# A change to a kernel

A Trainium2 kernel in Tile. Each change is traced through the code before it is run; then its result is given, and at the end why.

## The inputs

From the reference program:

~~~python
D_MODEL = 1024
BATCH = 1
SEQ = 1024
DEPTH = 1
DEC_BATCH = 8
DEC_SEQ = 8
PAST_LEN = 8192
PAGE_SIZE = 128
N_MIXERS = 4
G = D_MODEL // N_MIXERS
N_BLOCKS = 10
D_IN = N_BLOCKS * G
SC_WIDTH = 3
POOL_WINDOWS = (2, 4, 8, 16)
N_POOL = len(POOL_WINDOWS)
POOL_CH = G // N_POOL
POOL_BUF = max(POOL_WINDOWS) - 1
HGRN_HEADS = 4
HGRN_DK = G // HGRN_HEADS
HGRN_DV = G // HGRN_HEADS
HGRN_CHUNK = 64
CONF_WIDTH = 31
D_FF = -(-8 * D_MODEL // (3 * 256)) * 256
EPS = 1e-6
F_MIN = 1e-20
kernel_name = 'hybrid_shortconv_pool_hgrn2_conformer_step'
_drawn_inputs = setup_inputs
def setup_inputs(seed: int = 0) -> dict:
    key = jax.random.key(seed)
    ks = jax.random.split(key, 32)
    def nrm(k, shape, s):
        return jax.random.normal(k, shape, jnp.float32) * s
    def gain(k, shape):
        return 1.0 + 0.05 * jax.random.normal(k, shape, jnp.float32)
    return {
        'x_prompt': nrm(ks[0], (BATCH, SEQ, D_MODEL), 1.0),
        'x_sample': nrm(ks[1], (DEC_BATCH, DEC_SEQ, D_MODEL), 1.0),
        'state_conv': nrm(ks[2], (DEC_BATCH, DEPTH, SC_WIDTH - 1, G), 1.0),
        'state_pool': nrm(ks[3], (DEC_BATCH, DEPTH, POOL_BUF, G), 1.0),
        'state_hgrn': nrm(ks[4], (DEC_BATCH, DEPTH, HGRN_HEADS, HGRN_DK, HGRN_DV), 0.5),
        'state_conf': nrm(ks[5], (DEC_BATCH, DEPTH, CONF_WIDTH - 1, G), 0.5),
        'norm_mix_pre': gain(ks[6], (DEPTH, D_MODEL)),
        'norm_mix_post': gain(ks[7], (DEPTH, D_MODEL)),
        'w_in': nrm(ks[8], (DEPTH, D_MODEL, D_IN), D_MODEL ** -0.5),
        'conv_w': nrm(ks[9], (DEPTH, SC_WIDTH, G), SC_WIDTH ** -0.5),
        'pool_w': nrm(ks[10], (DEPTH, N_POOL, POOL_CH, POOL_CH), POOL_CH ** -0.5),
        'pool_scale': gain(ks[11], (DEPTH, G)),
        'hgrn_lb': nrm(ks[12], (DEPTH, G), 0.5),
        'hgrn_norm': gain(ks[13], (DEPTH, G)),
        'conf_dw': nrm(ks[14], (DEPTH, CONF_WIDTH, G), CONF_WIDTH ** -0.5),
        'conf_b': nrm(ks[15], (DEPTH, G), 0.02),
        'conf_ln_g': gain(ks[16], (DEPTH, G)),
        'conf_ln_b': nrm(ks[17], (DEPTH, G), 0.02),
        'w_out': nrm(ks[18], (DEPTH, N_MIXERS * G, D_MODEL), (N_MIXERS * G) ** -0.5),
        'norm_ffn_pre': gain(ks[19], (DEPTH, D_MODEL)),
        'norm_ffn_post': gain(ks[20], (DEPTH, D_MODEL)),
        'w_gate': nrm(ks[21], (DEPTH, D_MODEL, D_FF), D_MODEL ** -0.5),
        'w_up': nrm(ks[22], (DEPTH, D_MODEL, D_FF), D_MODEL ** -0.5),
        'w_down': nrm(ks[23], (DEPTH, D_FF, D_MODEL), D_FF ** -0.5),
    }
def setup_inputs(seed=0):
    import zlib
    import numpy as np
    out = dict(_drawn_inputs(seed))
    spreads = {}
    factors = {'hgrn_norm': 3.449, 'conf_b': 4.77, 'conf_ln_g': 2.777, 'conf_ln_b': 8.0}
    for name, (base, spread) in spreads.items():
        noise = np.random.default_rng([zlib.crc32(name.encode()), seed]).standard_normal(out[name].shape)
        drawn = base * np.exp(spread * noise) if base else spread * noise
        out[name] = __import__('jax').numpy.asarray(drawn.astype(out[name].dtype))
    for name, factor in factors.items():
        out[name] = (out[name] * factor).astype(out[name].dtype)
    return out
~~~

## The kernel

This version passes the check below. Parts that the changes do not touch are left out, as marked.

~~~python
from contextlib import ExitStack
from itertools import islice
import numpy as np
import concourse.bass as bass
import concourse.tile as tile
from concourse import mybir
F32 = mybir.dt.float32
F32R = mybir.dt.float32r
I32 = mybir.dt.int32
U32 = mybir.dt.uint32
AF = mybir.ActivationFunctionType
ALU = mybir.AluOpType
AX = mybir.AxisListType
PSUM = bass.MemoryType.PSUM
P = 128
SEQ = 1024
NB, TB = 8, 8
NT = SEQ + NB * TB
D = 1024
KT = D // P
G = 256
NF = 22
EPS = 1e-6
F_MIN = 1e-20
CH = [(0, 256), (256, 384), (640, 448)]
NG = SEQ // P
GRP = [(i * P, P) for i in range(NG)] + [(SEQ, NB * TB)]
GO = [i * P for i in range(NG)] + [NT - P]
PW = 272
NPAIR = 8
HG = [range(16, 19), range(19, 22)]
DC = [(0, 448), (448, 384), (832, 256)]
PIECES = (0, 544, 272, 816)
BIG = float(2.0 ** 33)
MAGIC = 0x5F3759DF
_PAR = [("g_mix", 8), ("g_mixpost", 8), ("g_ffn", 8), ("g_ffnpost", 8), ("conv_w", 6), ("pool_scale", 2),
# ... lines 37 to 41 left out
NPAR = _o
C_ID, C_HO, C_INV, C_SEL, C_IC, C_BM = 0, 128, 130, 132, 134, 166
NCON = 174
def body(ctx, tc, xT, win, wout, wgu, wdn, par, con, msk, poolw, s_conv, s_pool, s_hgrn, s_conf,
         yT, o_conv_p, o_pool_p, o_hgrn_p, o_conf_p, o_conv_s, o_pool_s, o_hgrn_s, o_conf_s, hd, hx):
    nc = tc.nc
    V, S, PE, GP, SY = nc.vector, nc.scalar, nc.tensor, nc.gpsimd, nc.sync
    cnt = [0]
    def T(pool, shape, tag, dt=F32, bufs=None):
        cnt[0] += 1
        kw = {} if bufs is None else {"bufs": bufs}
        return pool.tile(shape, dt, tag=tag, name=f"{tag}_{cnt[0]}", **kw)
    def TT(out, a, b, op=ALU.mult, eng=None):
        (eng or V).tensor_tensor(out, a, b, op)
    def TS(out, a, s1, s2, op0=ALU.mult, op1=ALU.add, eng=None):
        (eng or V).tensor_scalar(out=out, in0=a, scalar1=s1, scalar2=s2, op0=op0, op1=op1)
    def STT(out, a, s, b, op0=ALU.mult, op1=ALU.add, eng=None):
        (eng or V).scalar_tensor_tensor(out=out, in0=a, scalar=s, in1=b, op0=op0, op1=op1)
    def f32(ap):
        return ap.bitcast(F32)
    ph1, ph12 = ExitStack(), ExitStack()
    const = ctx.enter_context(tc.tile_pool(name="const", bufs=1, side="right"))
    xp = ctx.enter_context(tc.tile_pool(name="xp", bufs=1, side="right"))
    wp = ctx.enter_context(tc.tile_pool(name="wp", bufs=4, reuse_waits="tile"))
    mp = ph1.enter_context(tc.tile_pool(name="mp", bufs=1))
    yp = ph1.enter_context(tc.tile_pool(name="yp", bufs=1))
# ... lines 68 to 73 left out
    def pc(name, i):
        return prm[:, PCOL[name] + i:PCOL[name] + i + 1]
# ... lines 76 to 79 left out
    XH = [T(xp, [P, NT], f"xh{k}", F32R) for k in range(KT)]
    XL = [T(xp, [P, NT], f"xl{k}", F32R) for k in range(KT)]
    def rsqrt_steps(src, shape, scale, tag):
        def t(i, dt=F32):
            return T(const, shape, f"rs_{tag}{i}", dt)
# ... lines 85 to 97 left out
    def rsqrt(*args):
        for y in rsqrt_steps(*args):
            pass
        return y
    def rsqrt_pow(src, shape, scale, tag):
        m, y = T(const, shape, f"rs_{tag}m"), T(const, shape, f"rs_{tag}y")
        TS(m, src, scale, EPS)
        GP.tensor_tensor(y, m, mhalf[:, :1].to_broadcast(shape), ALU.pow)
        return y
    def load_w(src, kt=4):
        raw = T(wp, [P, 4 * P], "raw").rearrange("p (k c) -> p k c", c=P)
        SY.dma_start(raw, src)
        return raw
    def split_w(raw, hl):
        S.copy(hl[:, 0], raw)
        TT(hl[:, 1], raw, f32(hl[:, 0]), ALU.subtract)
    def mm_part(ps, hls, k, c):
        hl, kk, (o, n) = hls[k // 4], k % 4, CH[c]
        for wi, X in ((0, XH), (0, XL), (1, XH)):
            PE.matmul(ps[c][:, :n], hl[:, wi, kk], X[k][:, o:o + n], start=k == 0 and wi == 0 and X is XH,
                      stop=k == KT - 1 and wi == 1)
    mmp = ph12.enter_context(tc.tile_pool(name="mm", bufs=6, space=PSUM))
    smp = ph12.enter_context(tc.tile_pool(name="sm", bufs=2, space=PSUM))
    def sm():
        return T(smp, [P, 512], "sm")
    def mm3():
        return [T(mmp, [P, 512], "mm") for _ in CH]
    def ht(n=NT):
        return T(mp, [P, 16 + SEQ + NB * 24], "h", bufs=6)[:, :n]
    def zt(shape=None):
        return T(mp, shape or [P, NT], "z", bufs=2)
    def ut(n):
        return T(mp, [P, n], "u", bufs=2)
    ys = [T(yp, [P, NT], f"y{k}") for k in range(KT)]
    e = T(const, [P, 2], "lbe")
    mx = T(const, [P, 2], "lbm")
    V.tensor_copy(mx, prm[:, PCOL["lb"]:PCOL["lb"] + 2])
    TT(e, prm[:, PCOL["lb"]:PCOL["lb"] + 2], mx, ALU.subtract)
    S.activation(e, e, AF.Exp)
    V.reciprocal(mx, e)
    TT(e, e, mx)
    low = T(const, [P, 2], "low")
    oml = T(const, [P, 2], "oml")
    TT(low, e, e, ALU.subtract)
    TS(oml, low, -1.0, 1.0)
    def bcast(ps, col, n, off=0):
        PE.transpose(ps[:, off:off + n], col[:n].to_broadcast([n, P]), ident[:n, :n])
    wraw, wq = {}, {}
    def load_unit(n):
        wraw[n] = [load_w(win[n][:, h * 4:h * 4 + 4]) for h in range(2)]
    def prep_unit(n):
        if n not in wraw:
            load_unit(n)
        wq[n] = []
        for raw in wraw.pop(n):
            hl = T(wp, [P, 2, 4 * P], "wop", F32R).rearrange("p w (k c) -> p w k c", c=P)
            split_w(raw, hl)
            wq[n].append(hl)
    UNITS = (12, 10, 8, 18, 16, 13, 19, 11, 9, 17, 4, 2, 6, 0, 5, 3, 7, 1, 14, 15)
    U0, U1, U2, U3 = UNITS[:4]
    def load_half(n, h):
        wraw.setdefault(n, []).append(load_w(win[n][:, h * 4:h * 4 + 4]))
    def load_x(k, *cols):
        for o, n in cols or [(0, NT)]:
            SY.dma_start(ys[k][:, o:o + n], xT[k * P:(k + 1) * P, o:o + n])
    load_half(U0, 0)
    load_x(0, CH[0], (CH[1][0], NT - CH[1][0]))
    load_x(1)
    load_half(U0, 1)
    load_x(2)
    load_half(U1, 0)
    load_x(3)
    SY.dma_start(cst, con)
    load_x(4)
    load_half(U1, 1)
    for k in range(5, KT):
        load_x(k)
    load_unit(U2)
    SY.dma_start(taps, par[:, NPAR:])
    def split_x(k, scale, parts):
        for o, n in parts:
            if scale is None:
                S.copy(XH[k][:, o:o + n], ys[k][:, o:o + n])
                TT(XL[k][:, o:o + n], ys[k][:, o:o + n], f32(XH[k][:, o:o + n]), ALU.subtract)
            else:
                S.activation(XH[k][:, o:o + n], ys[k][:, o:o + n], AF.Copy, scale=scale)
                STT(XL[k][:, o:o + n], ys[k][:, o:o + n], scale, f32(XH[k][:, o:o + n]), ALU.mult, ALU.subtract)
    def mm_unit(n, *ks):
        for k in ks:
            for c in range(len(CH)):
                mm_part(pu[n], wq[n], k, c)
    def banks():
        return [T(mmp, [P, 512], "mm") for _ in CH]
    def prep_half(n, h):
        hl = T(wp, [P, 2, 4 * P], "wop", F32R).rearrange("p w (k c) -> p w k c", c=P)
        split_w(wraw[n][h], hl)
        wq.setdefault(n, []).append(hl)
    pu = {}
    HF, HQ, zv = {}, {}, []
    with tc.manual_schedule(engines={mybir.EngineType.Activation, mybir.EngineType.DVE, mybir.EngineType.PE}):
        sq = {}
        pu[U0], pu[U1] = banks(), banks()
        def square(k):
            sq[k] = ht(NT)
            S.activation(sq[k], ys[k], AF.Square)
            if k:
                TT(sq[0], sq[0], sq[k], ALU.add)
        prep_half(U0, 0)
        for k in range(KT):
            split_x(k, pc("g_mix", k), CH if k == 0 else [(0, NT)])
            if k == 1:
                prep_half(U0, 1)
            if k in (2, 5):
                prep_half(U1, k // 5)
            if k >= 1:
                square(k - 1)
            mm_unit(U0, k)
            if k >= 3:
                mm_unit(U1, k - 3)
        square(KT - 1)
        zv.append(zt())
        for c, (o, n) in enumerate(CH):
            S.copy(zv[0][:, o:o + n], pu[U0][c][:, :n])
        st = sm()
        V.memset(st[64:, 8:9], 1.0)
        for i, (go, gn) in enumerate(GRP):
            PE.matmul(st[:gn, i:i + 1], sq[0][:, go:go + gn], ones[:, :1], start=True, stop=True, skip_group_check=True)
        mm_unit(U1, 5)
        for r0 in rsqrt_steps(st[:, :9], [P, 9], 1.0 / D, "x"):
            pass
        prep_half(U2, 0)
        prep_half(U2, 1)
        load_unit(U3)
        mm_unit(U1, 6)
        pu[U2] = banks()
        rb0 = ht(NT)
        for c, (o, n) in enumerate(CH):
            ps = sm()
            for i, (go, gn) in enumerate(GRP):
                if o <= go < o + n:
                    bcast(ps, r0[:, i:i + 1], gn, go - o)
            S.copy(rb0[:, o:o + n], ps[:, :n])
            if c == 1:
                mm_unit(U1, 7)
        mm_unit(U2, *range(KT))
        def scale_x(k):
            if k >= 6:
                S.activation(XH[k], ys[k], AF.Copy, scale=pc("g_mix", k))
            else:
                STT(ys[k], ys[k], pc("g_mix", k), rb0, ALU.mult, ALU.mult)
                S.copy(XH[k], ys[k])
        def low_x(k):
            if k >= 6:
                STT(XL[k], ys[k], pc("g_mix", k), f32(XH[k]), ALU.mult, ALU.subtract)
            else:
                TT(XL[k], ys[k], f32(XH[k]), ALU.subtract)
        def evac_r(n):
            t = ht()
            for c, (o, w) in enumerate(CH):
                TT(t[:, o:o + w], pu[n][c][:, :w], rb0[:, o:o + w])
            return t
        for k in (6, 7):
            TT(ys[k], ys[k], rb0, eng=GP)
        for k in range(KT):
            scale_x(k)
            if k >= 1:
                low_x(k - 1)
            if k in (1, 2):
                prep_half(U3, k - 1)
            if k == 3:
                HF[0] = evac_r(U1)
            if k == 6:
                HQ[0] = evac_r(U2)
        low_x(KT - 1)
        S.activation(HF[0], HF[0], AF.Sigmoid)
        S.activation(HQ[0], HQ[0], AF.Silu)
    MM = 0.1135
    first, crit, bulk, due = [], [], [], []
    state = {"budget": 0.0, "tiny": 0}
    def fill(work, blocked):
        for g in list(work):
            if g not in blocked:
                try:
                    cost = next(g)
                except StopIteration:
                    next(w for w in (first, crit, bulk) if g in w).remove(g)
                    continue
                if cost is not None:
                    return cost
                blocked.append(g)
        return None
    def hook(budget):
        state["budget"] += budget
        for cost, fn in due:
            fn()
            state["budget"] -= cost
        due.clear()
        blocked = []
        while state["budget"] > 0:
            cost = fill(first + crit, blocked)
            if cost is None:
                cost = fill(bulk, blocked)
                if cost is None:
                    break
            elif cost < 0:
                state["tiny"] += 1
                if state["tiny"] % 3 == 0:
                    cost -= fill(bulk, blocked) or 0.0
            state["budget"] -= abs(cost)
        state["budget"] = min(state["budget"], 0.0)
    def drive(products):
        for n in products:
            hook(n * MM)
    def until(ready):
        for _ in range(10000):
            if ready():
                return
            hook(1.0)
        raise RuntimeError("no progress")
    free = {"h": 4, "z": 1, "u": 2, "sm": 2, "mm": 6, "v": 1, "attn": 1}
    def take(**want):
        while any(free[r] < n for r, n in want.items()):
            yield None
        give(**{r: -n for r, n in want.items()})
    def give(**got):
        for r, n in got.items():
            free[r] += n
    def pe(cost):
        state["budget"] += cost
    def chain(*gens):
        for g in gens:
            yield from g
    def run(gen):
        for _ in gen:
            pass
    done = set()
    def after(name):
        while name not in done:
            yield None
    def wait(n=1):
        for _ in range(n):
            yield None
    SP = 3
    def stats_rstd(sq, scale, tag, rhs=None, w=1):
        yield from take(sm=1)
        st = sm()
        for i, go in enumerate(GO):
            PE.matmul(st[:, i * w:(i + 1) * w], sq[:, go:go + P], ones[:, :1] if rhs is None else rhs,
                      start=True, stop=True, skip_group_check=True)
            pe(0.22)
            if i % SP == SP - 1:
                yield None
        yield from wait(1)
        held = True
        for r in rsqrt_steps(st[:, :9 * w], [P, 9 * w], scale, tag):
            if held:
                give(sm=1)
                held = False
            yield -0.2
        yield from wait(1)
        return r
    mk = T(mp, [P, P + 3 * 64], "mk", U32)
    SY.dma_start(mk, msk)
    MSK = {1: mk[:, 0:P], 4: mk[:, P:P + 64], 8: mk[:, P + 64:P + 128], 16: mk[:, P + 128:P + 192]}
    pw = T(mp, [P, 2, P], "pw")
    SY.dma_start(pw, poolw)
    attn = T(mp, [P, NG + 1, 2, P], "attn")
    GP.memset(attn, 0.0)
    qz = [T(mp, [P, 2, 256], f"qz{i}") for i in range(2)]
    for t in qz:
        GP.memset(t, 0.0)
    sbd = [T(mp, [P, P], f"sbd{i}") for i in range(3)]
    for t in sbd:
        GP.memset(t, 0.0)
    def pchunks(ps):
        return [((o, min(n, SEQ - o)), ps[c][:, :min(n, SEQ - o)]) for c, (o, n) in enumerate(CH)]
    def sample(ps):
        o, n = CH[-1]
        return ps[-1][:, SEQ - o:n].rearrange("p (b t) -> p b t", t=8)
    def evac(ps, out, func=AF.Copy):
        for c, (o, n) in enumerate(CH):
            S.activation(out[:, o:o + n], ps[c][:, :n], func)
    LW = 1
    sg, uu = {}, {}
    US = 30 + SEQ
    OFF = 10
    def d_gate(j, ps):
        yield from take(z=1)
        sg[j] = zt()
        evac(ps, sg[j], AF.Sigmoid)
        give(mm=3)
    def d_val(j, ps):
        yield from take(u=1)
# ... lines 391 to 402 left out
        TT(us[:, :, 30:38], sample(ps), g[:, SEQ:].rearrange("p (b t) -> p b t", t=8))
        give(mm=3, z=1)
        SY.dma_start(o_conf_p[j], u[:, SEQ:US])
        SY.dma_start(o_conf_s[j], us[:, :, 8:38])
# ... lines 407 to 449 left out
        give(u=1)
# ... lines 451 to 454 left out
        yield from take(h=2)
# ... lines 456 to 473 left out
        give(h=2)
# ... lines 475 to 490 left out
    def a_u(j, ps):
        yield from take(z=1)
        zu[j] = zt()
        evac(ps, zu[j])
        give(mm=3)
    def a_c(j, ps):
        yield from after(("acc", 0))
        while j not in zu:
            yield from wait(LW)
        yield from take(u=1)
# ... lines 501 to 509 left out
        TT(cs[:, :, 2:10], sample(ps), z[:, SEQ:].rearrange("p (b t) -> p b t", t=8))
        give(mm=3, z=1)
        SY.dma_start(o_conv_p[j], cu[:, SEQ:SEQ + 2])
        SY.dma_start(o_conv_s[j], cs[:, :, 8:10])
# ... lines 514 to 525 left out
        give(u=1)
        done.add(("conv a", j))
    def a_b(j, ps):
        yield from after(("conv a", j))
        for c, (o, n) in enumerate(CH):
            TT(ys[j][:, o:o + n], ps[c][:, :n], ys[j][:, o:o + n])
            yield 0.5
        give(mm=3)
        done.add(("y", j))
    BW = 16 + SEQ + NB * 24
    def b_p(j, ps):
        yield from take(u=1)
# ... lines 538 to 544 left out
        S.copy(s[:, :, 16:24], sample(ps))
        give(mm=3)
        SY.dma_start(o_pool_p[j], p[:, SEQ + 1:SEQ + 16])
        SY.dma_start(o_pool_s[j], s[:, :, 9:24])
        bulk.insert(0, b_pool(j, p, s))
    def b_pool(j, p, s):
        yield from after(("acc", j))
        yield from wait(2 * LW)
        yield from take(h=2)
# ... lines 554 to 557 left out
        tiles = [ht(BW) for _ in range(2)]
        for i in range(steps):
            nxt = tiles[i % 2]
            lo = 2 * sh - 1
            if i < steps - 1:
                TT(nxt[:, lo:], cur[:, lo:], cur[:, lo - sh:BW - sh], ALU.add)
            else:
                STT(nxt[:, lo:], cur[:, lo - sh:BW - sh], sel, cur[:, lo:])
            cur, sh = nxt, 2 * sh
            yield 1.4
        pool = tiles[steps % 2][:, :NT]
# ... lines 569 to 575 left out
        give(u=1, h=1)
# ... lines 577 to 586 left out
        give(h=1)
        done.add(("y", 2 + j))
    HV = {}
    def c_f(j, ps):
        yield from take(h=1)
        f = ht()
        evac(ps, f, AF.Sigmoid)
        give(mm=3)
        HF[j] = f
    def c_q(j, ps):
        yield from take(h=1)
        q = ht()
        evac(ps, q, AF.Silu)
        give(mm=3)
        HQ[j] = q
        crit.append(hgrn(j))
    def c_v(j, ps):
        if ps is None:
            z = zv[0]
        else:
            yield from take(z=1)
            z = zt()
            evac(ps, z)
            give(mm=3)
        yield from wait(2 * LW)
        yield from take(v=1)
# ... lines 613 to 629 left out
        give(z=1)
        HV[j] = v
        done.add(("v", j))
    HEADS = (slice(0, 64), slice(64, 128))
    def hgrn(j):
# ... lines 635 to 637 left out
        yield from take(h=1)
# ... lines 639 to 646 left out
        for hf, (o, n) in enumerate(((0, 512), (512, NT - 512))):
# ... lines 648 to 660 left out
            yield 1.1
            STT(bv[:, :, 0], kh[:, :, 0], 1.0 / BIG, fh[:, :, 1], ALU.mult, ALU.mult)
            TS(bv[:, :, 1], kh[:, :, 1], 1.0 / BIG, 0.0)
            STT(bv[:, :, 3], bv[:, :, 3], 1.0 / BIG, bv[:, :, 2], ALU.mult, ALU.mult)
            TT(bv[:, :, 3], bv[:, :, 3], kh[:, :, 3])
            STT(bv[:, :, 2], bv[:, :, 2], 1.0 / BIG, kh[:, :, 2], ALU.mult, ALU.mult)
            yield 1.2
            yield from wait(LW)
            if not hf:
                yield from take(attn=1)
            yield from take(sm=2)
            pss = [sm(), sm()]
            for g in range(4):
                for h, hs in enumerate(HEADS):
                    PE.matmul(pss[h][:, g * P:(g + 1) * P], kb[hs, g * P:(g + 1) * P], qa[hs, g * P:(g + 1) * P],
                              start=True, stop=True, skip_group_check=True)
                    pe(0.3)
            yield from wait(LW)
            for h in range(2):
                V.copy_predicated(attn[:, hf * 4:hf * 4 + 4, h], MSK[1].unsqueeze(1).to_broadcast([P, 4, P]),
                                  pss[h].rearrange("p (g t) -> p g t", t=P))
                yield 0.7
            give(sm=2)
            if hf:
                yield from take(sm=2)
                pss = [sm(), sm()]
                for h, hs in enumerate(HEADS):
                    PE.matmul(pss[h][:64, :64], kb[hs, 512:], qa[hs, 512:], start=True, stop=True)
                yield from wait(LW)
                for h in range(2):
                    V.copy_predicated(attn[:64, NG, h, :64], MSK[1][:64, :64], pss[h][:64, :64])
                give(sm=2)
                yield 0.3
            give(h=1)
        yield from take(h=1)
        t2 = ht(NT // 2).rearrange("p (b r) -> p b r", r=2)
        f2, q2, k2 = (t.rearrange("p (b r) -> p b r", r=2) for t in (f, q, kk))
        TT(t2, f2[:, :, 0].rearrange("p (b r) -> p b r", r=2), f2[:, :, 1].rearrange("p (b r) -> p b r", r=2))
        yield 0.6
        TT(q, q, f)
        yield 1.2
        TT(q2[:, :, 1], q2[:, :, 1], f2[:, :, 0])
        yield 0.6
        TT(qv[:, :, 2:4], qv[:, :, 2:4], t2[:, :, 0:1].to_broadcast([P, NT // 4, 2]))
        qb, kb_ = ({b: t[:, :NT if b == 4 else SEQ].rearrange("p (m two r) -> p m two r", two=2, r=b)
                    for b in (4, 8, 16, 32, 64)} for t in (q, kk))
        def spread_q(b):
            per = P // (2 * b)
            for hf in range(2):
                for h, hs in enumerate(HEADS):
                    S.copy(qz[hf][hs, h].rearrange("p (m r) -> p m r", r=b),
                           qb[b][hs, hf * 4 * per:(hf + 1) * 4 * per, 1, :])
        spread_q(4)
        yield 0.6
        TT(k2[:, :, 0], k2[:, :, 0], f2[:, :, 1])
        yield 0.6
        TT(kv[:, :, 0:2], kv[:, :, 0:2], t2[:, :, 1:2].to_broadcast([P, NT // 4, 2]))
        yield 0.6
        tots = {4: T(mp, [P, NT // 4], "tot4")}
        TT(tots[4], t2[:, :, 0], t2[:, :, 1])
        give(h=2)
        yield 0.4
        yield from wait(LW)
        for b in (4, 8, 16, 32, 64):
            n = NT if b == 4 else SEQ
            nblk = n // (2 * b)
            per = P // (2 * b)
            rows = P - b if b >= 16 else P
            pss = []
            for hf in range(2):
                yield from take(sm=1)
                ps = sm()
                pss.append(ps)
                for g in range(4):
                    o = (hf * 4 + g) * P
                    PE.matmul(ps[:rows, g * P:(g + 1) * P], kk[:, o:o + rows], qz[hf][:, :, g * 64:(g + 1) * 64],
                              start=True, stop=True, skip_group_check=True)
                    pe(0.22)
            yield from wait(LW)
            for hf, ps in enumerate(pss):
                ab = attn[:, hf * 4:hf * 4 + 4].rearrange("p g h (i two r) -> p (g h) i two r", i=per, two=2, r=b)
                pb = ps.rearrange("p (g i r) -> p g i r", i=per, r=b)
                if b < 16:
                    V.copy_predicated(
                        ab[:, :, :, 1, :],
                        MSK[b].rearrange("p (i r) -> p i r", r=b).unsqueeze(1).to_broadcast([P, NG, per, b]), pb)
                    yield 0.6
                else:
                    for i in range(per):
                        S.copy(ab[i * 2 * b:i * 2 * b + b, :, i, 1, :], pb[i * 2 * b:i * 2 * b + b, :, i, :])
            give(sm=2)
            if b == 4:
                yield from take(sm=2)
                pss = [sm(), sm()]
                for h, hs in enumerate(HEADS):
                    PE.matmul(pss[h][:64, :32], kk[hs, SEQ:], qb[4][hs, SEQ // 8:, 1, :], start=True, stop=True)
                yield from wait(LW)
                for h in range(2):
                    V.copy_predicated(
                        attn[:64, NG, h, :64].rearrange("p (i two r) -> p i two r", two=2, r=4)[:, :, 1, :],
                        MSK[4][:64, :32].rearrange("p (i r) -> p i r", r=4),
                        pss[h][:64, :32].rearrange("p (i r) -> p i r", r=4))
                give(sm=2)
                yield 0.2
            tv = tots[b][:, :2 * nblk].rearrange("p (m two) -> p m two", two=2)
            qr, kl = qb[b][:, :, 1, :], kb_[b][:, :, 0, :]
            TT(qr, qr, tv[:, :, 0:1].to_broadcast([P, nblk, b]))
            if b < 64:
                spread_q(2 * b)
            yield 0.6
            TT(kl, kl, tv[:, :, 1:2].to_broadcast([P, nblk, b]))
            yield 0.6
            tots[2 * b] = T(mp, [P, nblk], f"tot{2 * b}")
            TT(tots[2 * b], tv[:, :, 0], tv[:, :, 1])
            yield 0.2
            yield from wait(LW)
        yield from after(("v", j))
        v = HV[j]
        o_sb, sqo = q, kk
        s0 = T(mp, [P, 8, P], "s0")
        SY.dma_start(s0, s_hgrn[j])
        def k_token(g, tp):
            go, gn = GRP[g]
            PE.transpose(tp[:gn], kk[:, go:go + gn], ident)
            pe(0.11)
        def k_evac(g, tp):
            gn = GRP[g][1]
            kt = T(mp, [P, P], "khat", bufs=2)
            S.copy(kt[:gn], tp[:gn])
            return kt
        yield from take(sm=1)
# ... lines 792 to 794 left out
        give(sm=1)
        yield from wait(LW)
        for g in range(9):
# ... lines 798 to 800 left out
            op, up, tp = (ps[:, i * P:(i + 1) * P] for i in range(3))
            if g < 8:
                PE.matmul(up, kt[:gn], v[:gn, g], start=True, stop=True, skip_group_check=True)
                k_token(g + 1, tp)
                pe(0.22)
            for h, hs in enumerate(HEADS):
                PE.matmul(op[hs, :gn], v[:gn, g, hs], attn[:gn, g, h, :gn], start=True, stop=g == 0,
                          skip_group_check=True)
                pe(0.22)
            if g == 8:
                for b in range(NB):
                    PE.matmul(op[:, b * 8:(b + 1) * 8], s0[:, b], q[:, SEQ + b * 8:SEQ + (b + 1) * 8],
                              start=False, stop=True, skip_group_check=True)
                    pe(0.2)
                    if b % SP == SP - 1:
                        yield None
                give(attn=1)
            elif g > 0:
                PE.matmul(op[:, :gn], sbd[g % 3], q[:, go:go + gn], start=False, stop=True, skip_group_check=True)
                pe(0.22)
            yield from wait(LW)
            S.copy(o_sb[:, go:go + gn], op[:, :gn])
            S.activation(sqo[:, go:go + gn], op[:, :gn], AF.Square)
            if g < 8:
                nkt = k_evac(g + 1, tp)
                nx = sbd[(g + 1) % 3]
                for h, hs in enumerate(HEADS):
                    if g == 0:
                        V.tensor_copy(nx[hs, hs], up[hs, hs])
                    else:
                        STT(nx[hs, hs], sbd[g % 3][hs, hs], tots[128][hs, g:g + 1], up[hs, hs])
                give(sm=1)
                kt = nkt
                if g == 7:
                    for hs in HEADS:
                        SY.dma_start(o_hgrn_p[j][hs], nx[hs, hs])
                yield 0.4
            else:
                give(sm=1)
                yield from take(z=1)
                vx = zt([64, 2, 8, 64])
                for h, hs in enumerate(HEADS):
                    TT(vx[:, h], v[:64, 8, hs].unsqueeze(1).to_broadcast([64, 8, 64]),
                       cst[:64, C_BM:C_BM + 8].unsqueeze(2).to_broadcast([64, 8, 64]))
                    yield 0.6
                yield from wait(LW)
                yield from take(sm=1)
                up = sm()
                for h, hs in enumerate(HEADS):
                    PE.matmul(up[hs, :], kt[:64, hs], vx[:, h].rearrange("p b d -> p (b d)"), start=True, stop=True,
                              skip_group_check=True)
                    pe(0.9)
                give(v=1)
                for hs in HEADS:
                    TT(s0[hs, :, hs], s0[hs, :, hs], tots[8][hs, SEQ // 8:].unsqueeze(2).to_broadcast([64, 8, 64]))
                yield 1.2
                for hs in HEADS:
                    TT(s0[hs, :, hs], s0[hs, :, hs], up[hs].rearrange("p (b d) -> p b d", d=64), ALU.add)
                give(sm=1, z=1)
                for hs in HEADS:
                    SY.dma_start(o_hgrn_s[j][hs], s0[hs, :, hs])
                yield 0.6
        r = yield from stats_rstd(sqo, 1.0 / 64, "hd", rhs=headones, w=2)
        give(h=1)
        yield from take(z=1)
        rx = zt([P, 18, 64])
        S.copy(rx, r.unsqueeze(2).to_broadcast([P, 18, 64]))
        rx = rx.rearrange("p (g h) d -> p g (h d)", h=2)
        yield from wait(2 * LW)
        for c, (o, n) in enumerate(CH):
            yield from take(sm=1)
            ps = sm()
            for i, go in enumerate(GO):
                if o <= go < o + n:
                    PE.transpose(ps[:, go - o:go - o + P], rx[:, i], ident)
                    pe(0.11)
            yield from wait(LW)
            STT(ys[4 + j][:, o:o + n], o_sb[:, o:o + n], pc("hnorm", j), ps[:, :n], ALU.mult, ALU.mult)
            give(sm=1)
            yield 0.5
        give(z=1, h=1)
        done.add(("hgrn", j))
    def c_g(j, ps):
        yield from take(z=1)
        z = zt()
        evac(ps, z, AF.Silu)
        give(mm=3)
        yield from after(("hgrn", j))
        yield from wait(LW)
        for c, (o, n) in enumerate(CH):
            TT(ys[4 + j][:, o:o + n], ys[4 + j][:, o:o + n], z[:, o:o + n])
            yield 0.5
        give(z=1)
        done.add(("y", 4 + j))
    HANDLERS = {18: (d_gate, 0), 19: (d_gate, 1), 16: (d_val, 0), 17: (d_val, 1), 10: (c_f, 0), 11: (c_f, 1),
                12: (c_v, 0), 13: (c_v, 1), 8: (c_q, 0), 9: (c_q, 1), 14: (c_g, 0), 15: (c_g, 1),
                4: (a_u, 0), 5: (a_u, 1), 2: (a_c, 0), 3: (a_c, 1), 0: (a_b, 0), 1: (a_b, 1), 6: (b_p, 0), 7: (b_p, 1)}
    korder = (6, 7, 2, 3, 0, 1, 4, 5)
    reached = [0]
    def prep_steps(n):
        for raw in wraw.pop(n):
            hl = T(wp, [P, 2, 4 * P], "wop", F32R).rearrange("p w (k c) -> p w k c", c=P)
            split_w(raw, hl)
            wq.setdefault(n, []).append(hl)
            yield 0.6
    def unit(n, ps):
        order = korder if n == UNITS[-1] else range(KT)
        for k in order:
            hl, kk = wq[n][k // 4], k % 4
            for wi, X in ((0, XH), (0, XL), (1, XH)):
                for c, (o, w) in enumerate(CH):
                    PE.matmul(ps[c][:, :w], hl[:, wi, kk], X[k][:, o:o + w], start=k == order[0] and wi == 0 and X is XH,
                              stop=k == order[-1] and wi == 1)
                if wi == 1:
                    reached[0] += n == UNITS[-1]
                if wi == 1 or X is XH:
                    yield 8 if wi else 4
    turns = {"wop": 0, "raw": 0}
    WO = []
    rawp = [(wp, 4)]
    def wop(pools):
        pool, bufs = pools[turns["wop"] % len(pools)]
        turns["wop"] += len(pools) > 1
        return T(pool, [P, 2, 4 * P], "wop", F32R, bufs=bufs)
    def raw2k():
        pool, bufs = rawp[turns["raw"] % len(rawp)]
        turns["raw"] += 1
        return T(pool, [P, 2 * PW if bufs == 3 else 4 * P], "raw", bufs=bufs)[:, :4 * P]
    def split2k(raw, hl):
        S.copy(hl[:, 0], raw)
        TT(hl[:, 1], raw, f32(hl[:, 0]), ALU.subtract)
    def out_steps(pools):
        n = len(WO)
        WO.append([wop(pools) for h in range(2)])
        raws = [raw2k() for h in range(2)]
        for h in range(2):
            SY.dma_start(raws[h].rearrange("p (k c) -> p k c", c=P), wout[n][:, h * 4:h * 4 + 4])
        for h in (1, 0):
            yield 0.6
            split2k(raws[h], WO[n][h])
    def prep_out(pools):
        for _ in out_steps(pools):
            pass
    def put_y():
        for i, k in enumerate(korder):
            while reached[0] <= i:
                yield None
            yield from after(("y", k))
            for o, n in ([(0, NT)] if k != korder[-1] else [(o, PW) for o in PIECES]):
                S.copy(XH[k][:, o:o + n], ys[k][:, o:o + n])
                if n == NT:
                    yield None
                TT(XL[k][:, o:o + n], ys[k][:, o:o + n], f32(XH[k][:, o:o + n]), ALU.subtract)
                yield n * 0.0011
    with tc.manual_schedule(engines={mybir.EngineType.PE, mybir.EngineType.DVE}):
        for i, n in enumerate(UNITS):
            handler, j = HANDLERS[n]
            nxt = UNITS[i + 1] if i + 1 < len(UNITS) else None
            if n in pu:
                if n == U2:
                    first.append(c_v(0, None))
                    crit.append(hgrn(0))
                continue
            until(lambda: n in wq and len(wq[n]) == 2 and free["mm"] >= 3)
            give(mm=-3)
            ps = mm3()
            if nxt is not None:
                load_unit(nxt)
                first.append(chain(wait(3), prep_steps(nxt)))
            else:
                bulk.insert(0, chain(out_steps([(wp, 4)]), put_y()))
            if n == U3:
                state["budget"] = -12.0
            drive(unit(n, ps))
            del wq[n]
            first.append(handler(j, ps))
        bulk.insert(0, out_steps([(wp, 4)]))
        until(lambda: not first and not crit and not bulk)
    ph1.close()
    ph12.close()
    psp = ctx.enter_context(tc.tile_pool(name="psp", bufs=8, space=PSUM, reuse_waits="tile"))
    def bank():
        return T(psp, [P, 512], "p")
    phm, phw, ph3a = (ExitStack() for _ in range(3))
    px = ctx.enter_context(tc.tile_pool(name="px", bufs=9, side="right", reuse_waits="tile"))
    pm = phm.enter_context(tc.tile_pool(name="pm", bufs=1, side="right", reuse_waits="tile"))
    wqa = ctx.enter_context(tc.tile_pool(name="wqa", bufs=1, reuse_waits="tile"))
    wqb = phw.enter_context(tc.tile_pool(name="wqb", bufs=1, reuse_waits="tile"))
    WOPS = [(wqa, 6)] * 2 + [(wp, 4)] * 4 + [(wqa, 6)] * 4
    LAG = 2
    def stats(sq, n, st=None, last=True):
        gr = [min(a, n - P) for a in range(0, n, P)]
        first = st is None
        if first:
            st = bank()
        for i, a in enumerate(gr):
            PE.matmul(st[:, i:i + 1], sq[:, a:a + P], ones[:, :1], start=first and i == 0, stop=last, skip_group_check=True)
        return st, gr
    def spread(r, gr):
        ps = bank()
        for i, a in enumerate(gr):
            bcast(ps, r[:, i:i + 1], P, a)
        return ps
    def wide(ap):
        return ap.unsqueeze(1).to_broadcast([P, 4, PW])
    X2 = {}
    xTk = xT.rearrange("(k p) t -> p k t", p=P)
    x1k = yT.rearrange("(k p) t -> p k t", p=P)
    HALF = (slice(0, 4), slice(4, 8))
    def project(q):
        o = PIECES[q]
        m, acc = M[q], A[q]
        group = 3 if q == 0 else 1
        order = (5, 6, 7, 0, 1, 2, 3, 4) if q == 3 else range(KT)
        for n0 in range(0, KT, group):
            nts = [order[i] for i in range(n0, min(n0 + group, KT))]
            ps = {nt: bank() for nt in nts}
            for part in ((korder[:-1], korder[-1:]) if group > 1 else (korder[:4], korder[4:])):
                for nt in nts:
                    while len(WO) < min(nt + 3, KT):
                        prep_out([(wqa if len(WO) < 5 else wqb, 6)])
                    for k in part:
                        for wi, X in ((0, XH), (0, XL), (1, XH)):
                            kk = (k % 4) * P
                            PE.matmul(ps[nt][:, :PW], WO[nt][k // 4][:, wi, kk:kk + P], X[k][:, o:o + PW],
                                      start=k == korder[0] and wi == 0 and X is XH, stop=k == korder[-1] and wi == 1)
                    if part[-1] == korder[-1]:
# ... lines 1028 to 1037 left out
    def norm(sq, n, tag):
        st, gr = stats(sq, n)
        yield None
        for r in rsqrt_steps(st[:, :len(gr)], [P, len(gr)], 1.0 / D, tag):
            yield -0.2
        for _ in range(LAG):
            yield None
        rb = spread(r, gr)
        yield None
        return rb
# ... lines 1048 to 1094 left out
    TOP = {}
# ... lines 1096 to 1099 left out
        tiles = X2.pop(2 * pr) + X2.pop(2 * pr + 1)
# ... lines 1101 to 1111 left out
    TT_ = {}
    def split_t(pr):
        tiles = TT_[pr]
        for name, t in (("t2", tiles[3]), ("t3", tiles[2]), ("t4", tiles[1])):
            hi = T(tpp, [P, 4, PW], f"{name}_{pr}", F32R)
            S.copy(hi, t)
            lo = T(px, [P, 4, PW], "x", F32R)
            TT(lo, t, f32(hi), ALU.subtract)
            TOP[name, pr] = hi, lo
            yield 1.2
    def put_t1(pr):
        o = PIECES[2 * pr + 1]
        for k in range(4):
            S.copy(XH[k][:, o:o + PW], T1[pr][:, k])
            TT(XL[k][:, o:o + PW], T1[pr][:, k], f32(XH[k][:, o:o + PW]), ALU.subtract)
            yield 0.36
    def load_hidden(i):
        blk = [raw2k() for _ in range(4)]
        for b in range(4):
            SY.dma_start(blk[b], wgu[i][:, b])
        return blk
    def prep_plain(i, pool, raws=None):
        if raws is None:
            raws = load_hidden(i)
            for _ in range(4):
                yield None
        hid[i] = [wop([pool]) for _ in range(4)]
        for raw, hl in zip(raws, hid[i]):
            split2k(raw, hl)
            yield 0.6
# ... lines 1142 to 1176 left out
    PL = (16, 17, 18)
    NPL = len(PL)
    M, A = [{} for _ in range(4)], [[] for _ in range(4)]
# ... lines 1180 to 1195 left out
                    def post(ps=ps[1], g0=g0, o=o):
                        hst = T(pm, [P, PW], "sqa", bufs=2)
                        TT(hst, ps[:, :PW], g0)
                        SY.dma_start(hd[i][:, o:o + PW], hst)
# ... lines 1200 to 1212 left out
    for _ in range(6):
        next(prep[0], None)
        state["budget"] -= 0.6
        drive(islice(pj, 1))
    crit[:] = [chain(*prep), res[0], res[1], res[3], res[2]]
    for i in range(NPL):
        run(prep[i])
        if i == 1:
            bulk.append(combos(0))
        for q in range(2):
            run(res[q])
            drive(plain(PL[i], q))
    run(res[2])
    drive(chain(plain(PL[0], 2), plain(PL[1], 2)))
    run(chain(*crit))
    del crit[:]
    bulk.append(combos(1))
    drive(plain(PL[0], 3))
    run(chain(*bulk))
    del bulk[:]
    phw.close()
    tpp = ctx.enter_context(tc.tile_pool(name="tpp", bufs=1, reuse_waits="tile"))
    gate = [True]
    bulk += [split_t(0), put_t1(0), split_t(1)]
    drive(chain(plain(PL[2], 2), plain(PL[1], 3)))
    bulk.insert(1, prep_hidden(0, gate))
    drive(plain(PL[2], 3))
    gate[0] = False
    bulk.append(put_t1(1))
    run(chain(*bulk))
    for cost, fn in due:
        fn()
# ... lines 1245 to 1247 left out
    w4 = ctx.enter_context(tc.tile_pool(name="w4", bufs=1, reuse_waits="tile"))
    w3 = ph3a.enter_context(tc.tile_pool(name="w3", bufs=1, reuse_waits="tile"))
    def xop(name, pr):
        if name in ("t2", "t3", "t4"):
            return lambda kk, w: TOP[name, pr][w][:, kk]
        off, half = {"b11": (0, 0), "b21": (4, 0), "b22": (4, 1), "t1": (0, 1)}[name]
        o = PIECES[2 * pr + half]
        return lambda kk, w: (XH, XL)[w][off + kk][:, o:o + PW]
    OPS = ("b11", "t2", "t1", "b21", "t3", "b22", "t4")
    quads = {}
    def strassen(i, pr):
# ... lines 1259 to 1261 left out
        else:
            if i % 2 == 0:
                quads[pr] = T(px, [P, 4, PW], "x")
            hst = quads[pr][:, 2 * (i % 2):2 * (i % 2) + 2]
        def prod(ps, wop, name, first):
            x = xop(name, pr)
            for kk in range(4):
                for wi, xi in ((0, 0), (0, 1), (1, 0)):
                    PE.matmul(ps[:, :PW], wop[:, wi, kk * P:(kk + 1) * P], x(kk, xi),
                              start=first and kk == 0 and wi == 0 and xi == 0, stop=kk == 3 and wi == 1,
                              skip_group_check=True)
        def buf(tag):
            return T(w3, [P, PW], tag, bufs=2)
# ... lines 1275 to 1324 left out
    def put_split(t, to):
        hi = T(w3, [P, PW], "hi", F32R, bufs=3)
        S.copy(hi, t)
        TT(t.bitcast(F32R), t, f32(hi), ALU.subtract)
        for dst, src in zip(to, (f32(hi), t)):
            SY.dma_start(dst, src)
    def together(*gens):
        for _ in zip(*gens):
            for _ in range(2):
                if later:
                    later.pop(0)()
# ... lines 1336 to 1338 left out
    XS = [f"x{'hl'[i % 2]}{i // 2}" for i in range(2 * KT)]
    room = [None] * 4 + list(range(8)) + [None] * 3 + list(range(8, 16))
    def take():
        i = room.pop(0)
        t = T(px, [P, 4, PW], "x", F32R).rearrange("p a b -> p (a b)") if i is None else T(xp, [P, NT], XS[i], F32R)
        return i, t
    def start_wd(g, j):
        ks = HG[g]
        raw = raw2k()[:, :len(ks) * P]
        SY.dma_start(raw.rearrange("p (k c) -> p k c", c=P), wdn[j][:, ks[0]:ks[-1] + 1])
        return raw
    def split_wd(g, raw, pool=None):
        hl = wop([pool] if pool else WOPS)[:, :, :len(HG[g]) * P]
        split2k(raw, hl)
        return hl
    def load_wd(g, j, pool=None):
        return split_wd(g, start_wd(g, j), pool)
    def down(ps, g, wd, c, more=False, first=True):
        o, n = DC[c]
        for kk, k in enumerate(HG[g]):
            for wi, xi in ((0, 0), (0, 1), (1, 0)):
                PE.matmul(ps[:, :n], wd[:, wi, kk * P:(kk + 1) * P], hops[k][xi][:, o:o + n],
                          start=first and kk == 0 and wi == 0 and xi == 0,
                          stop=not more and k == HG[g][-1] and wi == 1)
    NL = 0
    NQ = KT // 2
    NGP = NPAIR // 2
    xop2 = {}
    class Stream:
        def __init__(self, items, ahead):
            self.items, self.raws, self.ahead = list(items), [], ahead
        def start(self):
            while self.items and len(self.raws) < self.ahead:
                begin, work = self.items.pop(0)
                self.raws.append((begin(), work))
        def step(self, n=1):
            for _ in range(n):
                self.start()
                if self.raws:
                    raw, work = self.raws.pop(0)
                    work(raw)
                    self.start()
# ... lines 1381 to 1383 left out
        def begin():
            if g:
                return None
            raw = T(w4, [P, 2 * PW], "raw", bufs=3).rearrange("p (q c) -> p q c", c=PW)
            SY.dma_start(raw, src[:, :2 * PW].rearrange("p (q c) -> p q c", c=PW))
            return raw
        def work(raw):
            i, t = take()
            if g:
                if mark:
                    TT(gate1, mark[0], mark[0], ALU.add, eng=GP)
                GP.dma_start(t, src.bitcast(F32R))
            t = t.rearrange("p (w q c) -> p w q c", w=2, q=2)
            if not g:
                S.copy(t[:, 0], raw)
                TT(t[:, 1], raw, f32(t[:, 0]), ALU.subtract, eng=V if e % 2 else GP)
            xop2[p, name] = t, i
# ... lines 1401 to 1404 left out
            def begin():
                raw = T(w4, [P, 2 * PW], "raw", bufs=3)[:, :n]
                SY.dma_start(raw, hd[k][:, o:o + n])
                return raw
            def work(raw):
                if c == 0:
                    hops[k] = [take()[1] for _ in range(2)]
                hi, lo = (h[:, o:o + n] for h in hops[k])
                S.copy(hi, raw)
                TT(lo, raw, f32(hi), ALU.subtract, eng=GP)
# ... lines 1415 to 1418 left out
    def load_ws(g, j):
        raws = [raw2k() for _ in range(2)]
        for raw, jj in zip(raws, (j, j + NQ)):
            SY.dma_start(raw.rearrange("p (k c) -> p k c", c=P), wdn[jj][:, 4 * g:4 * g + 4])
        return raws
# ... lines 1424 to 1447 left out
        at = {"b11": (ha, 0, 2), "b21": (ha, 1, 2), "t1": (h1, 0, 1), "t2": (h1, 2, 1), "t4": (hc, 0, 1), "t3": (h2, 0, 2),
              "b22": (h2, 1, 2)}
        out.update({n: [[h[:, w, (b + q * d) * P:(b + q * d + 1) * P] for q in range(2)] for w in range(2)]
                    for n, (h, b, d) in at.items()})
    def down2(g, j, pr, ws, accp):
        a, b, c = bank(), bank(), bank()
        oa, ob = PIECES[2 * pr], PIECES[2 * pr + 1]
        def prod(ps, name, first):
            for q in range(2):
                x = xop2[2 * g + q, name][0]
                for wi, xi in ((0, 0), (0, 1), (1, 0)):
                    PE.matmul(ps[:, :PW], ws[name][wi][q], x[:, xi, pr], start=first and q == 0 and wi == 0 and xi == 0,
                              stop=q == 1 and wi == 1, skip_group_check=True)
        def add(jj, o, ps):
            y = acc[jj][:, o:o + PW]
            TT(y, ps[:, :PW], y, ALU.add)
# ... lines 1464 to 1468 left out
        else:
            TT(y, a[:, :PW], y, ALU.add)
        for ps, name, first, jj, o in ((b, "t2", True, j, ob), (c, "t1", True, j + NQ, ob), (a, "b21", False, j, oa),
                                       (b, "t3", False, j + NQ, ob), (c, "b22", False, j, ob), (b, "t4", False, j + NQ, oa)):
            prod(ps, name, first)
            yield
            y = acc[jj][:, o:o + PW]
# ... lines 1476 to 1480 left out
    def add_p1(jj, q, eng=None):
        for pr in range(2):
            y = acc[jj][:, PIECES[2 * pr + q]:PIECES[2 * pr + q] + PW]
            TT(y, accp[pr][:, jj % NQ], y, ALU.add, eng=eng)
# ... lines 1485 to 1492 left out
    for i in rest[:-1]:
        if i > 0:
            run(prep_hidden(i))
        together(strassen(i, 0), strassen(i, 1))
        if i == rest[-3]:
            for _ in range(3):
                begin, work = xs.items.pop(0)
                work(begin())
    run(prep_hidden(NF - 1))
    rawp.pop()
    begin, work = wst.items.pop(0)
# ... lines 1504 to 1506 left out
    xs.step(1)
    run(prep.pop())
    wst.start()
    xs.step(8)
    ph3a.close()
    hp = ctx.enter_context(tc.tile_pool(name="hp", bufs=1, reuse_waits="tile"))
# ... lines 1513 to 1516 left out
    rawp.append((hq.enter_context(tc.tile_pool(name="hq", bufs=1, reuse_waits="tile")), 3))
# ... lines 1518 to 1549 left out
    hf = ctx.enter_context(tc.tile_pool(name="hf", bufs=1, reuse_waits="tile"))
# ... lines 1551 to 1574 left out
    with tc.manual_schedule(engines={mybir.EngineType.Activation, mybir.EngineType.DVE, mybir.EngineType.PE, mybir.EngineType.Pool}):
# ... lines 1576 to 1579 left out
        def ahead(i):
            if 0 < i < len(steps):
                c, j = steps[i]
                wds[c, NL, j] = load_wd(NL, j, (hf, 1) if i % 3 == 1 else (wqa, 6))
                if c == 0:
                    wds[NL + 1, j] = load_wd(NL + 1, j, (wp, 4) if j < 4 else (wqa, 6))
# ... lines 1586 to 1588 left out
        for i, (c, j) in enumerate(steps):
# ... lines 1590 to 1601 left out
            down(ps, NL, wds[c, NL, j], c, more=True)
            down(ps, NL + 1, wds[NL + 1, j], c, first=False)
            y = acc[j][:, o:o + n]
            TT(y, ps[:, :n], y, ALU.add)
# ... lines 1606 to 1643 left out
_OUTS = [("yT", (D, NT)), ("conv_p", (2, P, 2)), ("pool_p", (2, P, 15)), ("hgrn_p", (2, P, 64)),
         ("conf_p", (2, P, 30)), ("conv_s", (2, P, 8, 2)), ("pool_s", (2, P, 8, 15)), ("hgrn_s", (2, P, 8, 64)),
         ("conf_s", (2, P, 8, 30)), ("hd", (NF, P, NT)), ("hx", (NPAIR, 7, P, 4 * PW))]
def kernel(**inputs):
    import concourse.bacc as bacc
    from concourse.bass_utils import run_bass_kernel_spmd as run
    a = {k: np.asarray(v) for k, v in inputs.items()}
    c = np.ascontiguousarray
    def units(w):
        return c(w.reshape(KT, P, -1, P).transpose(2, 1, 0, 3))
    def cols(v):
        return v.reshape(-1, P).T
    def state(s):
        return c(s[:, 0].transpose(2, 0, 1).reshape(2, P, NB, -1))
# ... lines 1658 to 1677 left out
    args = [nc.dram_tensor(k, v.shape, mybir.dt.from_np(v.dtype), kind="ExternalInput").ap() for k, v in ins.items()]
    args += [nc.dram_tensor(k, s, F32, kind="ExternalOutput").ap() for k, s in _OUTS]
    with tile.TileContext(nc) as tc, ExitStack() as ctx:
        body(ctx, tc, *args)
    r = run(nc, [ins], core_ids=[0]).results[0]
    y = r["yT"].T
    def back(s, n):
        return c(s.reshape(G, n, -1).transpose(1, 2, 0)[:, None])
    def heads(s):
        return c(s.reshape(4, 64, -1, 64).transpose(2, 0, 1, 3)[:, None])
# ... lines 1688 to 1691 left out
~~~

## The check

Each version is built for the chip and then run in the instruction-level simulator with its race detector on. The run must end, and the outputs must be finite and agree with the reference within bounds. A version can fail by a data race, a semaphore race, a deadlock, NaN or inf, wrong values, a read of memory that it has not written, or a refusal by the build. The simulator fills memory that was never written with NaN and refuses most reads of bytes that still belong to an earlier tile. Tile gives a tile its slot at its first write; tiles of one tag take their slots in the order in which the code first writes them, while other ready work may be reordered; a deadlock over slots is found when the kernel is built.

## Change 1, to the kernel above

~~~diff
--- before.py
+++ after.py
@@ -966,7 +966,10 @@
             ps = mm3()
             if nxt is not None:
                 load_unit(nxt)
-                first.append(chain(wait(3), prep_steps(nxt)))
+                if n == U3:
+                    run(prep_steps(nxt))
+                else:
+                    first.append(chain(wait(3), prep_steps(nxt)))
             else:
                 bulk.insert(0, chain(out_steps([(wp, 4)]), put_y()))
             if n == U3:
~~~

### Trace

1. The single hunk, in the unit loop: for `n == U3` (unit 18, with `nxt` = 16), `prep_steps(16)` is run to its end at once, after `ps = mm3()` and `load_unit(nxt)` and before `drive(unit(n, ps))`. Before, it was queued as `chain(wait(3), prep_steps(nxt))`. It touches the tag "wop" of pool `wp` (`bufs=4`), the tag "raw" of `wp`, and the program order on DVE relative to the work that `hook` emits. No instruction is added or removed; two `S.copy` and two `TT` move earlier.

2. Are the operands ready? `load_unit(16)` fills `wraw[16]` with two raw tiles just above, and `prep_steps` pops them with `wraw.pop(n)`. The raw tiles so far: U0 two, U1 two, U2 two, U3 two, then unit 16 as the ninth and tenth. The slots they need come from raw tiles that `split_w` has already read in the first block. `load_unit` did not move, so this closes.

3. Count the "wop" tiles in write order: U0h0 (1), U0h1 (2), U1h0 (3), U1h1 (4), U2h0 (5), U2h1 (6), U3h0 (7, at `k == 1` of the scale loop), U3h1 (8, at `k == 2`), then 16h0 (9) and 16h1 (10). With 4 slots, tile 9 needs one of tiles 5 to 8 released, and here that is tile 5; tile 10 follows tile 6.

4. Who reads tiles 5 and 6? `mm_unit(U2, *range(KT))`, in the first `manual_schedule` block: tile 5 for k = 0..3, tile 6 for k = 4..7. All of these matmuls are emitted before the loop, so their release depends on nothing that comes after the moved lines. Tiles 7 and 8 are read by `unit(18, ps)`, which comes later, but they hold the other two slots. Live at once: 7, 8, 9, 10, exactly four.

5. Could the U2 matmuls themselves hang on something later? They write `pu[U2] = banks()`, the third set from `mmp` (`bufs=6`), which reuses the U0 banks, evacuated by `S.copy(zv[0][:, o:o + n], pu[U0][c][:, :n])` earlier. They are in the first block and unchanged. No cycle arises there.

6. The DVE order under `manual_schedule(engines={PE, DVE})`. The moved `TT(hl[:, 1], raw, f32(hl[:, 0]), ALU.subtract)` now precedes the DVE work of `hgrn(0)`. It waits for its raw DMA and for `S.copy(hl[:, 0], raw)`, which needs slot of tile 9 or 10 (step 4) and the DMA. ACT is not under manual order in this block; if it kept program order, the instructions ahead of the copy are those of the first block, ending with the Sigmoid on `HF[0]` and the Silu on `HQ[0]`, whose producers `evac_r` stand earlier on DVE. Was anything of `c_v` or `hgrn` emitted before? `until(...)` for n = 18: `wq[18]` has two entries from `prep_half`, and `free["mm"]` is 6, so `ready()` returns at once and no hook runs. The moved work depends only on earlier instructions.

7. PE side: `ps = mm3()` for unit 18 is first written by the first matmul of `unit`. Its banks come from U1, released by `evac_r(U1)` on DVE at `k == 3`, ahead of the moved `TT`. PE needs nothing from the moved lines until unit 16.

8. The knock-on in the software schedule. `state["budget"] = -12.0` is set after the change. Each k yields 4 and 8, so adds 12 × 0.1135 = 1.362; eight k add 10.9, which leaves the budget at −1.1. So during `drive(unit(18, ps))` the `while state["budget"] > 0` loop never runs. In the old version `prep_steps(16)` was therefore emitted only after all matmuls of unit 18, inside the `until` for n = 16, along with `c_v`, `d_gate(0)` and `hgrn(0)`. Now that `until` finds `len(wq[16]) == 2` and `free["mm"] == 3` at once, so unit 16 starts with `d_gate(0)` not yet run.

9. Does that break handler order? `mm3()` for unit 16 takes the U2 banks, released by `evac_r(U2)`. During its drive the budget turns positive after the first k: `first` holds `c_v(0)`, `d_gate(0)`, and the prep of unit 13. `free["z"]` is 1; `c_v(0, None)` uses `zv[0]` without taking, so `d_gate` takes it, writes `sg[0]` and gives `mm=3`. `d_gate(0)` stands ahead of `d_val(0)` in `first`, so `sg[0]` exists when `d_val` runs. Prep of unit 13 makes wop tiles 11 and 12, which follow 7 and 8, whose readers (unit 18) are all emitted. `load_unit(13)` raw tiles follow raw 7 and 8, long read.

10. The later interleave shifts. Slot use for "h", "z", "u", "sm", "mm" is gated by `take`/`give`; the bodies of d_val, c_v, d_conv and hgrn that decide whether the counts are exact are partly left out.

11. Weighing: the riskiest new access is the early write of wop tiles 9 and 10, closed by `mm_unit(U2, *range(KT))` standing before it. Data dependencies are tracked per tile, so values are unchanged. A slot deadlock from the shifted interleave remains possible but is not shown by printed lines. The forecast is a pass.

Verdict before the run: it passes the check (chance of passing: 85 in 100).

### Result

The version deadlocked.

~~~text
DeadlockException: Deadlock detected!
Tile s0_287_2297 (needed by I-2298, InstDMACopy from kernel.py::781) is waiting for a slot of tag 's0' of pool 'mp' (bufs=1); all of that tag's slots are held by s0_170_1269.
Tile u_259_2041 (needed by I-2042, InstMemset from kernel.py::540) is waiting for a slot of tag 'u' of pool 'mp' (bufs=2); all of that tag's slots are held by u_205_1562, u_239_1869.
Tile raw_279_2202 (needed by I-2203, InstDMACopy from kernel.py::109) is waiting for a slot of tag 'raw' of pool 'wp' (bufs=4); all of that tag's slots are held by raw_243_1889, raw_244_1891, raw_257_2034, raw_258_2036.
Tile wop_266_2099 (needed by I-2100, InstTensorCopy from kernel.py::112) is waiting for a slot of tag 'wop' of pool 'wp' (bufs=4); all of that tag's slots are held by wop_219_1724, wop_220_1727, wop_247_1955, wop_248_1958.
Tile z_238_1865 (needed by I-1866, InstActivation from kernel.py::379) is waiting for a slot of tag 'z' of pool 'mp' (bufs=2); all of that tag's slots are held by z_130_912, z_228_1808.
Tile tot8_231_1827 (needed by I-1828, InstTensorTensor from kernel.py::55) is waiting for a slot of tag 'tot8' of pool 'mp' (bufs=1); all of that tag's slots are held by tot8_139_1016.
If the tiles on a line above must be live at the same time, raise bufs= for their tag or give some of them another tag.
  line 1683, in kernel: with tile.TileContext(nc) as tc, ExitStack() as ctx:
~~~

## Trying a fix

The lowest-numbered waiter is I-2298's elder I-1828: tot8_231_1827 needs the single tot8 slot, held by tot8_139_1016. These are hgrn(1)'s and hgrn(0)'s `tots[8]`. hgrn(0) reads its tile last in the `s0` multiply at g == 8, but runs `give(attn=1)` earlier, with takes of z and sm in between. That lets hgrn(1) reach its b == 4 total first. DVE order is manual, so the write stands ahead of the read that must free its slot. Running `run(prep_steps(nxt))` early shifted the generators' interleaving; the other lines wait on later instructions and likely follow. A repair must order that one write after hgrn(0)'s read. Gating there, where hgrn(1) holds no sm or z, costs no space and keeps the early attn release.

~~~diff
--- before.py
+++ after.py
@@ -771,4 +771,6 @@
             TT(kl, kl, tv[:, :, 1:2].to_broadcast([P, nblk, b]))
             yield 0.6
+            if b == 4 and j:
+                yield from after(("tot8", 0))
             tots[2 * b] = T(mp, [P, nblk], f"tot{2 * b}")
             TT(tots[2 * b], tv[:, :, 0], tv[:, :, 1])
@@ -854,4 +856,5 @@
                 for hs in HEADS:
                     TT(s0[hs, :, hs], s0[hs, :, hs], tots[8][hs, SEQ // 8:].unsqueeze(2).to_broadcast([64, 8, 64]))
+                done.add(("tot8", j))
                 yield 1.2
                 for hs in HEADS:
~~~

The second hgrn now emits its `tot8` write only after both `s0` multiplies of the first, so DVE order agrees with the slot order. While it waits it holds neither sm nor z, which hgrn(0) still needs, so the two should not block each other. No tile is added. The remaining risk is that the shifted schedule exposes another single-buffer tile in a left-out line, or a wait on h there; a pass is likely. Chance of passing: 80 in 100.

The patched version passed the check.

The pass confirms that ordering the one write after the read cures the fault; the patched version was not run on a chip. "A repair must order that one write" is too strong: a second slot for the tag would also break the wait, space permitting. Given up is overlap: past b == 4, `hgrn(1)` waits for the multiplies of `hgrn(0)`. The two hunks work only as a pair.

## Why change 1 failed

The rule comes from the code and the message: on an engine that `manual_schedule` lists, the first write of a tile of a one-slot tag never gets its slot if it is ordered before the last read of the previous tile on that engine. The "tot" tags have one slot in `mp`, and no `take` counts them. The same lines stand in the original kernel, likely protected only by where the interleave fell. The build finds the cycle.

On a chip. The build stops while the instructions are being ordered, so no program exists and nothing reaches a chip.

The trace in hindsight. Step 10 stopped short, though its words are true: "Slot use for "h", "z", "u", "sm", "mm" is gated by `take`/`give`". It listed some of the gated tags and never asked which tags of `mp` are missing from `free`. `T(mp, [P, nblk], f"tot{2 * b}")` is printed, and both `hgrn(0)` and `hgrn(1)` create it.

The window is printed too. `UNITS` puts 13 and 19, which both take "z", before 9, which starts `hgrn(1)`, and 17, whose `d_val` returns one. So `hgrn(0)` can stall at its `take(z=1)` while `hgrn(1)` advances. Step 11, "not shown by printed lines", is therefore false of the hazard; only the exact crossing depends on costs that are left out.

Step 8 saw the shift correctly. The trace named no second fault, and the run of the patched version showed none.

To carry over. When a change shifts the interleave of generators under `manual_schedule`, list every tag, with its number of slots, that several generators create and that no `take`/`give` counts. Check whether a tile's first write can be emitted, on an engine in manual order, before the last use of the tile whose slot it needs, where that use is on the same engine or waits for a later instruction there.
